# Reordering of the ScalarE and VectorE instruction streams in the expert-phase prologue, with a small scratch-buffer cleanup

A Trainium2 kernel in raw Bass, reviewed for correctness before it was run.

## The reference

~~~python
import math
import jax, jax.numpy as jnp
from jax import lax
import numpy as np
D_MODEL = 1024
BATCH = 1
SEQ = 256
DEPTH = 2
GRID_W = 64
CTX_LEN = 256
N_HEADS = D_MODEL // 128
HEAD_DIM = 64
V_DIM = 2 * HEAD_DIM
QK_WIDTH = N_HEADS * 2 * HEAD_DIM
V_WIDTH = N_HEADS * V_DIM
F_GROUPS = 4
F_WIDTH = D_MODEL // 2
F_GROUP_DIM = F_WIDTH // F_GROUPS
IN_WIDTH = 2 * QK_WIDTH + V_WIDTH + F_WIDTH
Q_BLOCK = 128
ROPE_THETA = 10000.0
ROPE_AXIS_DIM = HEAD_DIM // 2
ROPE_HALF = ROPE_AXIS_DIM // 2
ATTN_SCALE = HEAD_DIM ** -0.5
N_EXPERTS = 16
N_GROUPS = 4
EXPERTS_PER_GROUP = N_EXPERTS // N_GROUPS
TOP_K = 2
D_EXPERT = D_MODEL // 2
EPS = 1e-6
kernel_name = "hybrid_diffattn_fourier_groupmoe_dit"
def rmsnorm(x, g):
    xf = x.astype(jnp.float32)
    y = xf * lax.rsqrt(jnp.mean(xf * xf, axis=-1, keepdims=True) + EPS)
    return (y * g.astype(jnp.float32)).astype(x.dtype)
def ada_chunks(cond, w, b):
    m = jax.nn.silu(cond) @ w + b
    return jnp.split(m, 6, axis=-1)
def modulate(h, shift, scale):
    return h * (1 + scale) + shift
def axial_rope_tables(n_tokens):
    rows = n_tokens // GRID_W
    row = jnp.broadcast_to(jnp.arange(rows)[:, None], (rows, GRID_W)).reshape(-1)
    col = jnp.broadcast_to(jnp.arange(GRID_W)[None, :], (rows, GRID_W)).reshape(-1)
    inv = ROPE_THETA ** (-jnp.arange(ROPE_HALF, dtype=jnp.float32) / ROPE_HALF)
    ang = jnp.concatenate([row[:, None] * inv, col[:, None] * inv], axis=-1)
    return jnp.cos(ang), jnp.sin(ang)
def apply_axial_rope(x, cos, sin):
    S = x.shape[1]
    xs = x.astype(jnp.float32).reshape(*x.shape[:-1], 2, 2, ROPE_HALF)
    x1, x2 = xs[..., 0, :], xs[..., 1, :]
    c = cos.reshape(S, 2, ROPE_HALF)[None, :, None, None]
    s = sin.reshape(S, 2, ROPE_HALF)[None, :, None, None]
    out = jnp.stack([x1 * c - x2 * s, x1 * s + x2 * c], axis=-2)
    return out.reshape(x.shape).astype(x.dtype)
def diff_attend(q, k, v, lam):
    s = jnp.einsum('bqhmd,bkhmd->bhmqk', q, k, preferred_element_type=jnp.float32) * ATTN_SCALE
    p = jax.nn.softmax(s, axis=-1)
    a = p[:, :, 0] - lam * p[:, :, 1]
    o = jnp.einsum('bhqk,bkhe->bqhe', a.astype(v.dtype), v, preferred_element_type=jnp.float32)
    return o.astype(v.dtype)
def fourier_mix(f):
    B, L, _ = f.shape
    fg = f.astype(jnp.float32).reshape(B, L, F_GROUPS, F_GROUP_DIM)
    z = jnp.fft.fftn(fg, axes=(1, 3), norm="ortho").real
    return z.reshape(B, L, F_WIDTH).astype(f.dtype)
def split_proj(u):
    lead = u.shape[:-1]
    q = u[..., :QK_WIDTH].reshape(*lead, N_HEADS, 2, HEAD_DIM)
    k = u[..., QK_WIDTH:2 * QK_WIDTH].reshape(*lead, N_HEADS, 2, HEAD_DIM)
    v = u[..., 2 * QK_WIDTH:2 * QK_WIDTH + V_WIDTH].reshape(*lead, N_HEADS, V_DIM)
    f = u[..., 2 * QK_WIDTH + V_WIDTH:]
    return q, k, v, f
def merge_branches(h, o, f, lam_init, g_subln, w_attn_out, w_four_out, w_gate, b_gate, w_out):
    o = rmsnorm(o, g_subln) * (1.0 - lam_init)
    y_attn = o.reshape(*o.shape[:-2], V_WIDTH) @ w_attn_out
    y_four = fourier_mix(f) @ w_four_out
    gates = jax.nn.sigmoid((h @ w_gate + b_gate).astype(jnp.float32)).astype(h.dtype)
    g_attn, g_four = gates[..., :D_MODEL], gates[..., D_MODEL:]
    return (g_attn * y_attn + g_four * y_four) @ w_out
def token_mixer(h_lat, h_ctx, w_in, lam, lam_init, g_subln, w_attn_out, w_four_out,
                w_gate, b_gate, w_out, cos, sin, with_ctx_out):
    B, S, _ = h_lat.shape
    q_l, k_l, v_l, f_l = split_proj(h_lat @ w_in)
    q_l = apply_axial_rope(q_l, cos, sin)
    k_l = apply_axial_rope(k_l, cos, sin)
    if with_ctx_out:
        q_c, k_c, v_c, f_c = split_proj(h_ctx @ w_in)
    else:
        u_kv = h_ctx @ w_in[:, QK_WIDTH:2 * QK_WIDTH + V_WIDTH]
        k_c = u_kv[..., :QK_WIDTH].reshape(*u_kv.shape[:-1], N_HEADS, 2, HEAD_DIM)
        v_c = u_kv[..., QK_WIDTH:].reshape(*u_kv.shape[:-1], N_HEADS, V_DIM)
    k_all = jnp.concatenate([k_c, k_l], axis=1)
    v_all = jnp.concatenate([v_c, v_l], axis=1)
    n_blk = S // Q_BLOCK
    qb = q_l.reshape(B, n_blk, Q_BLOCK, N_HEADS, 2, HEAD_DIM).swapaxes(0, 1)
    o_l = lax.map(lambda qq: diff_attend(qq, k_all, v_all, lam), qb)
    o_l = o_l.swapaxes(0, 1).reshape(B, S, N_HEADS, V_DIM)
    out_l = merge_branches(h_lat, o_l, f_l, lam_init, g_subln, w_attn_out, w_four_out,
                           w_gate, b_gate, w_out)
    if with_ctx_out:
        o_c = diff_attend(q_c, k_c, v_c, lam)
        out_c = merge_branches(h_ctx, o_c, f_c, lam_init, g_subln, w_attn_out, w_four_out,
                               w_gate, b_gate, w_out)
        return out_l, out_c
    return out_l, None
def moe(h, w_router, b_router, w_e_gate, w_e_up, w_e_down):
    aff = jax.nn.sigmoid(jnp.matmul(h, w_router, preferred_element_type=jnp.float32))
    sel = aff + b_router.astype(jnp.float32)
    group_score = lax.top_k(sel.reshape(-1, N_GROUPS, EXPERTS_PER_GROUP), TOP_K)[0].sum(-1)
    g_idx = jnp.argmax(group_score, axis=-1)
    in_group = (jnp.arange(N_EXPERTS) // EXPERTS_PER_GROUP)[None, :] == g_idx[:, None]
    _, top_idx = lax.top_k(jnp.where(in_group, sel, -jnp.inf), TOP_K)
    w_top = jnp.take_along_axis(aff, top_idx, axis=-1)
    w_top = w_top / jnp.sum(w_top, axis=-1, keepdims=True)
    gates = jnp.einsum('nk,nke->ne', w_top,
                       jax.nn.one_hot(top_idx, N_EXPERTS, dtype=jnp.float32)).astype(h.dtype)
    y = jnp.zeros_like(h)
    for e in range(N_EXPERTS):
        he = jax.nn.silu(h @ w_e_gate[e]) * (h @ w_e_up[e])
        y = y + gates[:, e:e + 1] * (he @ w_e_down[e])
    return y
def setup_inputs(seed: int = 0) -> dict:
    key = jax.random.key(seed)
    ks = jax.random.split(key, 24)
    f32 = jnp.float32
    L, D = DEPTH, D_MODEL
    nrm = lambda k, shape, s: jax.random.normal(k, shape, f32) * s
    return {
        "x": nrm(ks[0], (BATCH, SEQ, D), 1.0),
        "c": nrm(ks[1], (BATCH, D), 1.0),
        "ctx": nrm(ks[2], (BATCH, CTX_LEN, D), 1.0),
        "c_ctx": nrm(ks[3], (D,), 1.0),
        "w_ada": nrm(ks[4], (L, D, 6 * D), 0.5 * D ** -0.5),
        "b_ada": nrm(ks[5], (L, 6 * D), 0.02),
        "g_norm1": 1.0 + nrm(ks[6], (L, D), 0.02),
        "w_in": nrm(ks[7], (L, D, IN_WIDTH), D ** -0.5),
        "lam_qk": nrm(ks[8], (L, 4, HEAD_DIM), 0.1),
        "g_subln": 1.0 + nrm(ks[9], (L, V_DIM), 0.02),
        "w_attn_out": nrm(ks[10], (L, V_WIDTH, D), V_WIDTH ** -0.5),
        "w_four_out": nrm(ks[11], (L, F_WIDTH, D), F_WIDTH ** -0.5),
        "w_gate": nrm(ks[12], (L, D, 2 * D), D ** -0.5),
        "b_gate": nrm(ks[13], (L, 2 * D), 0.02),
        "w_out": nrm(ks[14], (L, D, D), D ** -0.5),
        "g_norm2": 1.0 + nrm(ks[15], (L, D), 0.02),
        "w_router": nrm(ks[16], (D, N_EXPERTS), D ** -0.5),
        "b_router": nrm(ks[17], (N_EXPERTS,), 0.01),
        "w_e_gate": nrm(ks[18], (L, N_EXPERTS, D, D_EXPERT), D ** -0.5),
        "w_e_up": nrm(ks[19], (L, N_EXPERTS, D, D_EXPERT), D ** -0.5),
        "w_e_down": nrm(ks[20], (L, N_EXPERTS, D_EXPERT, D), D_EXPERT ** -0.5),
        "g_final": 1.0 + nrm(ks[21], (D,), 0.02),
    }
def reference(x, c, ctx, c_ctx, w_ada, b_ada, g_norm1, w_in, lam_qk, g_subln, w_attn_out,
              w_four_out, w_gate, b_gate, w_out, g_norm2, w_router, b_router,
              w_e_gate, w_e_up, w_e_down, g_final):
    B, S, D = x.shape
    cos, sin = axial_rope_tables(S)
    for i in range(DEPTH):
        last = i == DEPTH - 1
        lam_init = 0.8 - 0.6 * math.exp(-0.3 * i)
        lp = lam_qk[i].astype(jnp.float32)
        lam = jnp.exp(jnp.sum(lp[0] * lp[1])) - jnp.exp(jnp.sum(lp[2] * lp[3])) + lam_init
        sh1, sc1, ga1, sh2, sc2, ga2 = [m[:, None, :] for m in ada_chunks(c, w_ada[i], b_ada[i])]
        csh1, csc1, cga1, csh2, csc2, cga2 = ada_chunks(c_ctx, w_ada[i], b_ada[i])
        h_l = modulate(rmsnorm(x, g_norm1[i]), sh1, sc1)
        h_c = modulate(rmsnorm(ctx, g_norm1[i]), csh1, csc1)
        out_l, out_c = token_mixer(h_l, h_c, w_in[i], lam, lam_init, g_subln[i], w_attn_out[i],
                                   w_four_out[i], w_gate[i], b_gate[i], w_out[i], cos, sin,
                                   not last)
        x = x + ga1 * out_l
        h2_l = modulate(rmsnorm(x, g_norm2[i]), sh2, sc2)
        if last:
            y = moe(h2_l.reshape(-1, D), w_router, b_router, w_e_gate[i], w_e_up[i], w_e_down[i])
            x = x + ga2 * y.reshape(B, S, D)
        else:
            ctx = ctx + cga1 * out_c
            h2_c = modulate(rmsnorm(ctx, g_norm2[i]), csh2, csc2)
            toks = jnp.concatenate([h2_c, h2_l], axis=1)
            y = moe(toks.reshape(-1, D), w_router, b_router, w_e_gate[i], w_e_up[i],
                    w_e_down[i]).reshape(B, CTX_LEN + S, D)
            ctx = ctx + cga2 * y[:, :CTX_LEN]
            x = x + ga2 * y[:, CTX_LEN:]
    return rmsnorm(x, g_final)
_drawn_inputs = setup_inputs
def setup_inputs(seed=0):
    import zlib
    import numpy as np
    out = dict(_drawn_inputs(seed))
    spreads = {}
    factors = {'g_norm1': 4.028, 'lam_qk': 3.019, 'g_subln': 3.098, 'b_gate': 4.179, 'g_final': 2.75}
    for name, (base, spread) in spreads.items():
        noise = np.random.default_rng([zlib.crc32(name.encode()), seed]).standard_normal(out[name].shape)
        drawn = base * np.exp(spread * noise) if base else spread * noise
        out[name] = __import__('jax').numpy.asarray(drawn.astype(out[name].dtype))
    for name, factor in factors.items():
        out[name] = (out[name] * factor).astype(out[name].dtype)
    return out
~~~

## The kernel before

This version passed the check below.

Parts that the change does not touch are left out, as marked.

~~~python
import math
from contextlib import ExitStack
import numpy as np
import concourse.bass as bass
from concourse import mybir
F32 = mybir.dt.float32
F32R = mybir.dt.float32r
I32 = mybir.dt.int32
U32 = mybir.dt.uint32
ACT = mybir.ActivationFunctionType
ALU = mybir.AluOpType
AX = mybir.AxisListType
P = 128
D = 1024
KT = D // P
T = 512
SEQ = 256
DEPTH = 2
HEADS = 8
HD = 64
FW = D // 2
FG = FW // P
NE = 16
DE = D // 2
KE = DE // P
EPS = 1e-6
ATT_SCALE = HD ** -0.5
BIG = 3.0e38
CK = 2
CW = 512
RAW = 8
SPL = 4
AG = 6 * D // CW
AR = 4 * AG
CPAD = 2 * AR - 4
BANKS = 7
EXP_CHUNKS = 12
CAP = (128, 80)
V_BADA, V_G1, V_G2, V_BG, V_SUB, V_GF, V_C = 0, 48, 56, 64, 80, 81, 89
V_ROWS = 105
C_ID, C_ONE, C_TRI = 0, 128, 256
C_RC, C_RS = 384, 640
C_CD = 896
C_CL, C_SL = 1152, 1664
C_KG, C_KE = 2176, 2180
C_IOTA, C_TOK = 2196, 2324
C_COLS = 2332
def constants():
# ... lines 49 to 53 left out
    tok = np.arange(SEQ)
    d = p % HD
    axis, half, j = d // 32, (d % 32) // 16, d % 16
    inv = 10000.0 ** (-j / 16.0)
# ... lines 58 to 90 left out
def build(nc, x, c, ctx_tok, c_ctx, w_ada, b_ada, g_norm1, w_in, lam_qk, g_subln, w_attn_out,
# ... lines 92 to 103 left out
    KB = 1024
# ... lines 105 to 110 left out
    X = view("x_feat", [P, KT, T], F32, rX)
    E = view("att_e", [P, 2, 2, T], F32, rX)
    A = view("att_a", [P, 2, T], F32, rX + 8 * KB)
    AT = view("att_at", [P, 2, T], F32, rX + 12 * KB)
    Hhi = view("h_hi", [P, KT, T], F32R, rH)
    Hlo = view("h_lo", [P, KT, T], F32R, rH + 16 * KB)
    O = view("o_tok", [P, 4, HEADS, P], F32, rH)
# ... lines 118 to 121 left out
    QK = view("qk", [P, 2 * HEADS, T], F32, rQ)
# ... lines 123 to 138 left out
    V = view("v_tok", [P, 4, D], F32, rV)
    FT = view("f_feat", [P, FG, T], F32, rV)
    osq = view("o_sq", [P, 4, P], F32, rH + 16 * KB)
    ot32 = view("ot32", [P, 2, T], F32, rV)
    sg = view("sg", [P, DE], F32, rV)
    gu = view("gu", [P, DE], F32, rV + 2 * KB)
    he = view("he", [P, DE], F32, rV + 4 * KB)
    hehi = view("he_hi", [P, KE, P], F32R, rV + 6 * KB)
    helo = view("he_lo", [P, KE, P], F32R, rV + 8 * KB)
    hT32 = view("he32", [P, KE, P], F32, rV + 10 * KB)
    G = view("g_four", [P, KT, T], F32, rG)
    GA = view("g_attn", [P, KT, T], F32, rG + 16 * KB)
    Y = view("dft_y", [P, 2, FG, 2, 2 * P], F32, rG + 16 * KB)
    rt = view("rope_t", [P, 2, SEQ], F32, rG + 16 * KB)
    tok0 = view("tok0", [P, 4, D], F32, rG)
    y1 = view("y1", [P, 4, D], F32, rG)
    token_major = view("token_major", [P, 4, D], F32, rH)
    zsq = view("z_sq", [P, 2, D], F32, rH + 16 * KB)
    y2 = view("y2", [P, 4, D], F32, rG + 16 * KB)
    ada_row = [view("ada_row_h", [P, CW], F32, rH + 30 * KB), view("ada_row_v", [P, CW], F32, rV + 8 * KB)]
    ada_row.append(ada_row[0])
    xT32 = view("xT32", [P, KT, P], F32, rG)
    def small(name, shape, dt=F32):
        return view(name, shape, dt, place(int(np.prod(shape[1:])) * 4))
    vrow = view("vrow", [P, P], F32, rV)
    vrow1 = view("vrow1", [P, P], F32, rV + KB)
    vec = [small(f"vec{i}", [P, V_ROWS]) for i in range(DEPTH)]
    mod = [small(f"mod{i}", [P, 48, 2]) for i in range(DEPTH)]
    sc1 = [small(f"sc1_{i}", [P, KT, 2]) for i in range(DEPTH)]
    sc2 = [small(f"sc2_{i}", [P, KT, 2]) for i in range(DEPTH)]
    csig = small("csig", [P, 16])
    csil = small("csil", [P, 16])
    cond = small("cond", [P, KT, CPAD], F32R)
    wr = small("wr", [P, KT, NE])
    brb = small("brb", [P, NE])
    epst = small("epst", [P, 1])
    warmed = small("warmed", [P, 1])
    lamv = view("lamv", [P, 4 * DEPTH, HD], F32, rV + 2 * KB)
    lprod = view("lprod", [P, 2 * DEPTH, HD], F32, rV + 4 * KB)
    lsum = small("lsum", [P, 2 * DEPTH])
    lexp = small("lexp", [P, 2 * DEPTH])
    nlam = small("nlam", [P, DEPTH])
    gsub = small("gsub", [P, 1])
    amax = small("amax", [P, 2, 2])
    aneg = small("aneg", [P, 2, 2])
    asum = small("asum", [P, 2, 2])
    arec = small("arec", [P, 4, 2])
    arec1 = small("arec1", [P, 2])
    zss = small("zss", [P, 3, 2])
    oss = small("oss", [P, 4 * HEADS])
    ostd = small("ostd", [P, 4 * HEADS])
    orin = small("orin", [P, 4 * HEADS])
    r_at = [rV]
    def passing(name, shape, dt=F32):
        o = r_at[0]
        r_at[0] += -(-int(np.prod(shape[1:])) * 4 // 32) * 32
        return view(name, shape, dt, o)
    affT = passing("affT", [P, T])
    aff = passing("aff", [P, 4, NE])
    sel = passing("sel", [P, 4, NE])
    pr = passing("pr", [P, 4, 4, 6])
    gsc = passing("gsc", [P, 4, 4])
    gmx = passing("gmx", [P, 4])
    geq = passing("geq", [P, 4, 4])
    ing = passing("ing", [P, 4, 4])
    msk = passing("msk", [P, 4, NE])
    ta = passing("ta", [P, 4, NE])
    tb = passing("tb", [P, 4, NE])
    tm = passing("tm", [P, 4])
    oh1 = passing("oh1", [P, 4, NE])
    oh2 = passing("oh2", [P, 4, NE])
    asg = passing("asg", [P, 5, NE])
    w12 = passing("w12", [P, 2, 4])
    wsum = passing("wsum", [P, 4])
    gates = small("gates", [P, 2, 4])
    rank = passing("rank", [P, 5, NE])
    cum = passing("cum", [P, 2, NE])
    off = passing("off", [P, 4, NE])
    mrank = passing("mrank", [P, 4, NE])
    start_f = passing("start_f", [P, NE])
    pos = passing("pos", [P, 4, NE])
    loc_f = passing("loc_f", [P, 2, 4])
    loc = small("loc", [P, 2, 4], U32)
    starts = small("starts", [P, NE], I32)
    tokr = small("tokr", [P, 4, 2], F32R)
    ids = small("ids", [P, NE], U32)
    idn = small("idn", [P, 2], U32)
    most_f = passing("most_f", [P, 1])
    most = small("most", [P, 1], I32)
    ps = es.enter_context(nc.psum_tensor("ps", [P, 8, 512], F32))
    ROWS = 2 * T + 4 * P
    xkeep = nc.dram_tensor("xkeep", (P, KT * T), F32).ap()
    hbuf = nc.dram_tensor("hbuf", (T, D), F32).ap()
    hsort = nc.dram_tensor("hsort", (ROWS, D), F32).ap()
    ybuf = nc.dram_tensor("ybuf", (ROWS, D), F32).ap()
    def sem(name):
        return es.enter_context(nc.semaphore(name))
    def per_layer(*names):
        return [[sem(f"{name}_{i}") for i in range(DEPTH)] for name in names]
    raw_in = [sem(f"raw_in{i}") for i in range(RAW)]
    hi_ready, lo_ready, w_used = sem("hi_ready"), sem("lo_ready"), sem("w_used")
    cst_in, cst2_in, tok_in, small_in = sem("cst_in"), sem("cst2_in"), sem("tok_in"), sem("small_in")
    vec_in = [sem("vec0_in"), sem("vec1_in")]
    filled, pad_out = sem("filled"), sem("pad_out")
    tile_done = sem("tile_done")
    free_act, free_dve = sem("free_act"), sem("free_dve")
    dve_chain = sem("dve_chain")
    cond_sig, cond_sil, cond_hi, cond_ready = sem("cond_sig"), sem("cond_sil"), sem("cond_hi"), sem("cond_ready")
    ada_rows = sem("ada_rows")
    mod_a, mod_b = sem("mod_a"), sem("mod_b")
    n_sq, n_squ, n_xn, n_hf, n_hi, n_lo = (sem(f"n_{k}") for k in ("sq", "squ", "xn", "hf", "hi", "lo"))
    norms = {"n1_0": 0, "n2_0": 1, "n1_1": 2, "n2_1": 3}
    x_kept, x_back, roped, z_hi = per_layer("x_kept", "x_back", "roped", "z_hi")
    lam_in, lam_s, lam_e = sem("lam_in"), sem("lam_s"), sem("lam_e")
    a_s, a_neg, a_exp, a_comb, a_tr, a_trc, a_pv, a_oc = (
        sem(f"a_{k}") for k in ("s", "neg", "exp", "comb", "tr", "trc", "pv", "oc"))
    o_ss, o_std, o_nrm, ot_h, ot_l, m_f, m_h, m_l = per_layer(
        "o_ss", "o_std", "o_nrm", "ot_h", "ot_l", "m_f", "m_h", "m_l")
    rt_asg, rt_loc, h_out, e_out, y_free, f_sort = per_layer("rt_asg", "rt_loc", "h_out", "e_out", "y_free", "f_sort")
    picked, e_ids, fetching = sem("picked"), sem("e_ids"), sem("fetching")
    e_in = [sem("e_in_a"), sem("e_in_b")]
    e_xt, e_xh, e_xl, e_sig, e_gu, e_he, e_ht, e_hh, e_hl, e_ya, e_yd = (
        sem(f"e_{k}") for k in ("xt", "xh", "xl", "sig", "gu", "he", "ht", "hh", "hl", "ya", "yd"))
    f_go, f_in, f_dn, f_out, f_pe, f_act, f_dve = per_layer("f_go", "f_in", "f_dn", "f_out", "f_pe", "f_act", "f_dve")
# ... lines 263 to 285 left out
    ADA_A = 16
# ... lines 287 to 295 left out
    ADA_TURN = {("V", 0): 1, ("WA", 1): 2}
# ... lines 297 to 398 left out
    def turned(t, cap):
        return t[:, :, :].rearrange("p (b k) t -> p b k t", k=4)[:, :, :, 0:cap]
    def turned_ps(b0, nb, cap):
        return ps[:, b0:b0 + nb, 0:4 * cap].rearrange("p b (k t) -> p b k t", k=4)
    def spread(ap, shape):
        return ap.to_broadcast(shape)
    def load_vectors(eng, i):
        rows = [(V_C, c[0], 8), (V_C + 8, c_ctx, 8), (V_BADA, b_ada[i], 48), (V_G1, g_norm1[i], 8),
# ... lines 407 to 409 left out
    block = es.enter_context(nc.Block())
    @block.sync
    def _(sp):
        sp.dma_start(cst[:, 0:C_TRI], consts[:, 0:C_TRI]).then_inc(cst_in, 16)
        for s_, src in enumerate((ctx_tok, x)):
            sp.dma_start(tok0[:, 2 * s_:2 * s_ + 2, :], src[0].rearrange("(t p) n -> p t n", p=P)).then_inc(tok_in, 16)
        load_vectors(sp, 0)
        for n in range(ADA_A):
            load(sp, n, w_chunk(w_ada[0], CK * (n % 4), CW * (n // 4)))
        sp.dma_start(cst[:, C_TRI:], consts[:, C_TRI:]).then_inc(cst2_in, 16)
        for i in range(DEPTH):
            if i:
                sp.wait_ge(y_in[3], 32 * i)
            for n, (s, ch) in enumerate(stream_of(i)):
                load(sp, mix0[i] + n, chunk_of(i, s, ch))
            nb = exp0[i]
            def weights(n, w, e, it=None):
                for ch in range(4):
                    k, cc = (ch % 2, ch // 2) if w is w_e_down else (ch, 0)
                    load(sp, n + ch, w_chunk(w[i, e], CK * k, CW * cc), it, 24)
            for e in range(2):
                weights(nb + 8 * e, w_e_gate, e)
                weights(nb + 8 * e + 4, w_e_up, e)
            with sp.Fori(0, NE // 2 - 1) as it:
                for j in range(2):
                    weights(nb + 16 + 12 * j, w_e_down, 2 * it + j, it)
                    weights(nb + 20 + 12 * j, w_e_gate, 2 * it + j + 2, it)
                    weights(nb + 24 + 12 * j, w_e_up, 2 * it + j + 2, it)
            for e in (NE - 2, NE - 1):
                weights(nb + EXP_CHUNKS * NE - 4 * (NE - e), w_e_down, e)
            sp.wait_ge(rt_loc[i], 1)
            over = sp.value_load(most[0:1, 0:1], min_val=0, max_val=T)
            nt = len(tiles[i])
            with sp.If(over > CAP[i]):
                sp.wait_ge(lo_ready, exp0[i] + NE * EXP_CHUNKS)
                with sp.Fori(0, NE) as e:
                    first = sp.value_load(starts[0:1, bass.ds(e, 1)], min_val=0, max_val=2 * T)
                    for r in range(nt):
                        k = e * nt + r
                        sp.wait_ge(f_go[i], k + 1)
                        sp.dma_start(xg[:, 0, :], hsort[bass.ds(first + r * P, P), :]).then_inc(f_in[i], 16)
                        for m, w in enumerate((w_e_gate, w_e_up)):
                            sp.dma_start(raw[:, 4 * m:4 * m + 4, :, :].rearrange("p s k n -> p (s k) n"),
                                         w[i, e].rearrange("(k p) n -> p k n", p=P)).then_inc(f_in[i], 16)
                        sp.wait_ge(f_pe[i], k * 4 + 2)
                        sp.dma_start(raw[:, 0:4, :, :].rearrange("p s k n -> p (s k n)").rearrange("p (k n) -> p k n", n=D),
                                     w_e_down[i, e].rearrange("(k p) n -> p k n", p=P)).then_inc(f_dn[i], 16)
                        sp.wait_ge(f_dve[i], k * 5 + 5)
                        sp.dma_start(ybuf[bass.ds(first + r * P, P), :], ytile[:, 0, :]).then_inc(f_out[i], 16)
                        sp.wait_ge(f_out[i], (k + 1) * 16)
                        sp.sem_inc(f_go[i], 1)
        for t in range(2):
            sp.wait_ge(out_ready, t + 1)
            sp.dma_start(out[0, t * P:(t + 1) * P, :], outt[:, t, :]).then_inc(out_done, 16)
        sp.wait_ge(out_done, 32)
    @block.gpsimd
    def _(pool):
        pool.memset(cond[:, :, :].bitcast(F32), 0.0).then_inc(filled, 1)
        pool.memset(epst[:, :], EPS).then_inc(filled, 1)
        pool.memset(zrow[:, :], 0.0).then_inc(filled, 1)
        load_vectors(pool, 1)
        pool.dma_start(lamv[:, :, :], lam_qk.rearrange("(a l) m d -> a (l m) d", a=1).to_broadcast([P, 4 * DEPTH, HD])).then_inc(lam_in, 16)
        pool.dma_start(wr[:, :, :], w_router.rearrange("(k p) n -> p k n", p=P)).then_inc(small_in, 16)
        pool.dma_start(brb[:, :], b_router.rearrange("(a n) -> a n", a=1).to_broadcast([P, NE])).then_inc(small_in, 16)
        pool.wait_ge(filled, 3)
        pool.wait_ge(n_lo, KT)
        for r in range(T // P, ROWS // P):
            pool.dma_start(hsort[r * P:(r + 1) * P, :], zrow[:, :]).then_inc(pad_out, 16)
        for i in range(DEPTH):
            wait_all_emptied(pool, (i, "n1"))
            pool.wait_ge(roped[i], 1)
            pool.dma_start(xkeep, X[:, :, :].rearrange("p k t -> p (k t)")).then_inc(x_kept[i], 16)
            pool.wait_ge(x_kept[i], 16)
            pool.wait_ge(a_oc, first_item[i] + len(items[i]))
            pool.dma_start(X[:, :, :].rearrange("p k t -> p (k t)"), xkeep).then_inc(x_back[i], 16)
            pool.wait_ge(h_out[i], 16 * len(tiles[i]))
            wait_emptied(pool, (i, "ids", 0))
            pool.sem_inc(y_free[i], 2)
            cap = CAP[i]
            def first_row(e):
                return pool.value_load(starts[0:1, bass.ds(e, 1)], min_val=0, max_val=2 * T)
            def fetch(e, j):
                pool.tensor_copy(idn[0:cap, j:j + 1], ids[0:cap, bass.ds(e, 1)]).then_inc(e_ids, 1)
                pool.wait_ge(e_ids, NE * i + e + 1)
                pool.sem_inc(fetching, 1)
                pool.indirect_dma_start(xg[0:cap, j, :], None, hbuf,
                                        bass.IndirectOffsetOnAxis(ap=idn[0:cap, j:j + 1], axis=0)).then_inc(e_in[j], 16)
            def store(e, j, first=False):
                pool.wait_ge(e_ya, NE * i + e + 1)
                pool.wait_ge(e_yd, NE * i + e + 1)
                if not first:
                    pool.wait_ge(e_out[i], e * 16)
                    pool.sem_inc(y_free[i], 1)
                pool.dma_start(ybuf[bass.ds(first_row(e), cap), :], ytile[0:cap, j, :]).then_inc(e_out[i], 16)
            def refetch(e, j):
                pool.wait_ge(e_xt, NE * i + e - 1)
                fetch(e, j)
            fetch(0, 0)
            fetch(1, 1)
            refetch(2, 0)
            refetch(3, 1)
            wait_emptied(pool, (i, "ids", 3))
            pool.wait_ge(rt_loc[i], 1)
            store(0, 0, first=True)
            with pool.Fori(0, NE // 2 - 2) as it:
                for j in range(2):
                    refetch(2 * it + 4 + j, j)
                    store(2 * it + 1 + j, 1 - j)
            for e in range(NE - 3, NE):
                store(e, e % 2)
            pool.wait_ge(e_out[i], NE * 16)
            over = pool.value_load(most[0:1, 0:1], min_val=0, max_val=T)
            with pool.If(over > CAP[i]):
                if i == 0:
                    pool.wait_ge(pad_out, 16 * (ROWS // P - T // P))
                for t in tiles[i]:
                    pool.dma_start(y1[:, t, :], hbuf[t * P:(t + 1) * P, :]).then_inc(f_sort[i], 16)
                pool.wait_ge(f_sort[i], 16 * len(tiles[i]))
                for s in range(2):
                    for t in tiles[i]:
                        pool.indirect_dma_start(hsort, bass.IndirectOffsetOnAxis(ap=loc[:, s, t:t + 1], axis=0),
                                                y1[:, t, :], None).then_inc(f_sort[i], 16)
                pool.wait_ge(f_sort[i], 48 * len(tiles[i]))
# ... lines 533 to 539 left out
    def _(pe):
# ... lines 541 to 622 left out
        def attention(i):
# ... lines 624 to 627 left out
            for j in range(len(its) + 3):
                if j < len(its):
# ... lines 630 to 632 left out
                    for m_ in range(2):
                        d = slice(m_ * HD, (m_ + 1) * HD)
                        m = pe.matmul(ps[:, 2 * (j % 2) + m_, 0:keys(q)], QK[d, h, q * P:(q + 1) * P],
                                      QK[d, HEADS + h, 0:keys(q)], start=True, stop=True)
# ... lines 637 to 672 left out
        for i in range(DEPTH):
# ... lines 674 to 753 left out
            wait_all_emptied(pe, key)
            nb, cb, cap = exp0[i], NE * i, CAP[i]
            def turn_tokens(e, j):
                pe.wait_ge(e_in[j], (8 * cb + 16) + (e - j) * 8)
# ... lines 758 to 791 left out
            for e in range(2):
                turn_tokens(e, e)
                into_hidden(nb + 8 * e, e, 0)
                if e:
                    turn_hidden(0)
                into_hidden(nb + 8 * e + 4, e, 1)
            with pe.Fori(0, NE // 2 - 1) as it:
                for j in range(2):
                    e = 2 * it + (2 + j)
                    n = nb + 16 + 12 * j
                    turn_tokens(e, j)
                    down(n, 2 * it + j, it)
                    into_hidden(n + 4, e, 0, it)
                    turn_hidden(2 * it + (1 + j))
                    into_hidden(n + 8, e, 1, it)
            n = nb + NE * EXP_CHUNKS - 8
            down(n, NE - 2)
            turn_hidden(NE - 1)
# ... lines 810 to 859 left out
    def _(act):
# ... lines 861 to 998 left out
        for i in range(DEPTH):
            n0 = mix0[i]
            for ch in range(ahead[i]):
                split_hi(act, n0 + ch)
            if i == 0:
                act.wait_ge(mod_a, 1)
            else:
                norm_squares("n1_1", 0, lambda k: (0, "yT", k))
                norm_rms("n1_1", 0)
                act.wait_ge(mod_b, 2)
            norm_apply(f"n1_{i}", 0, lambda k, s: sc1[i][:, k, s:s + 1], lambda k, s: mod[i][:, k, s:s + 1], True,
                       {2 * ch - 1: n0 + ch for ch in range(ahead[i], 4)})
            at_chunk = {n: sc for sc, n in place_of[i].items()}
            for n in range(n0 + 4, exp0[i] + SPL):
                s, ch = at_chunk.get(n - SPL, (None, 0))
                if ch == 3:
                    empty_step(i, s)
                if n - 3 == place_of[i][(("GF", 0), 0)]:
                    dft_channels(i)
                if n - 3 == place_of[i][(("GF", 1), 0)]:
                    dft_tokens(i)
                if n - SPL == place_of[i][(("WA", 0), 0)]:
                    attention(i)
                if n < exp0[i]:
                    split_hi(act, n)
                if n == place_of[i][(("WO", 1), 3)]:
                    norm_squares(f"n2_{i}", col0[i], lambda k: (i, "WO", 0, k), range(4))
            norm_squares(f"n2_{i}", col0[i], lambda k: (i, "WO", k // 4, k % 4), range(4, KT))
            norm_rms(f"n2_{i}", col0[i])
            act.wait_ge(mod_b, 1)
            norm_apply(f"n2_{i}", col0[i], lambda k, s: sc2[i][:, k, s:s + 1], lambda k, s: mod[i][:, 24 + k, s:s + 1], False)
            key = (i, "log")
            warm(ACT.Sigmoid)
            wait_tile(act, key)
            act.activation(affT[0:NE, col0[i]:T], bank(key)[0:NE, col0[i]:T], ACT.Sigmoid).then_inc(free_act, 1)
            for t in tiles[i]:
                for half in range(2):
                    key = (i, "h2", t, half)
                    wait_tile(act, key)
                    act.activation(h2tok[:, t, half * CW:(half + 1) * CW], bank(key), ACT.Copy).then_inc(free_act, 1)
                wait_emptied(act, key)
                act.dma_start(hbuf[t * P:(t + 1) * P, :], h2tok[:, t, :]).then_inc(h_out[i], 16)
            nb, cb, cap = exp0[i], NE * i, CAP[i]
            def tokens_hi(e):
                act.wait_ge(e_xt, cb + e + 1)
                act.activation(turned(xhi, cap), turned_ps(4, 2, cap), ACT.Copy).then_inc(e_xh, 1)
            def splits(n, count, it=None):
                for ch in range(count):
                    split_hi(act, n + ch, it, 24)
            def sigmoid(n, it=None):
                act.wait_ge(w_used, scaled(n, it, 24))
                act.activation(sg[0:cap, :], ps[0:cap, 0, :], ACT.Sigmoid).then_inc(e_sig, 1)
            def hidden_hi(e):
                act.wait_ge(e_ht, cb + e + 1)
                act.activation(turned(hehi, cap), turned_ps(6, 1, cap), ACT.Copy).then_inc(e_hh, 1)
            def result(n, e, j, it=None):
                act.wait_ge(w_used, scaled(n, it, 24))
                act.wait_ge(y_free[i], e + 1)
                act.activation(ytile[0:cap, j, 0:CW], ps[0:cap, 2, :], ACT.Copy).then_inc(e_ya, 1)
            act.wait_ge(w_used, nb)
            splits(nb, 4)
            act.wait_ge(h_out[i], 16 * len(tiles[i]))
            tokens_hi(0)
            splits(nb + 4, 8)
            act.wait_ge(rt_loc[i], 1)
            sigmoid(nb + 4)
            splits(nb + 12, 4)
            tokens_hi(1)
            with act.Fori(0, NE // 2 - 1) as it:
                for j in range(2):
                    n = nb + 16 + 12 * j
                    splits(n, 4, it)
                    sigmoid(n - 4, it)
                    hidden_hi(2 * it + j)
                    splits(n + 4, 4, it)
                    tokens_hi(2 * it + 2 + j)
                    splits(n + 8, 3, it)
                    result(n + 4, 2 * it + j, j, it)
                    splits(n + 11, 1, it)
            n = nb + NE * EXP_CHUNKS - 8
            splits(n, 4)
            sigmoid(n - 4)
            hidden_hi(NE - 2)
            splits(n + 4, 4)
            result(n + 4, NE - 2, 0)
            hidden_hi(NE - 1)
            result(n + 8, NE - 1, 1)
            if i == DEPTH - 1:
                for k in range(1, KT, 2):
                    wait_tile(act, ("last", k))
                    act.activation(token_major[:, k // 2, CW:D], bank(("last", k)), ACT.Copy).then_inc(free_act, 1)
            over = act.value_load(most[0:1, 0:1], min_val=0, max_val=T)
            with act.If(over > CAP[i]):
                with act.Fori(0, NE * len(tiles[i])) as r:
                    act.wait_ge(f_pe[i], r * 4 + 2)
                    act.activation(sg[:, :], ps[:, 0, :], ACT.Sigmoid).then_inc(f_act[i], 1)
                    act.wait_ge(f_dve[i], r * 5 + 5)
        warm(ACT.Sqrt)
        for t in range(2):
            act.wait_ge(y_in[2 + t], 32 * DEPTH)
            act.activation(y1[:, 2 + t, :], y1[:, 2 + t, :], ACT.Identity, scale=gates[:, 0, 2 + t:3 + t]).then_inc(z_first, 1)
        for t in range(2):
            act.wait_ge(z_sum, t + 1)
            act.activation(zsq[:, t, :], y2[:, 2 + t, :], ACT.Square, accum_out=zss[:, 0, t:t + 1]).then_inc(z_ss, 1)
            act.wait_ge(z_ss, t + 1)
            act.activation(zss[:, 1, t:t + 1], zss[:, 0, t:t + 1], ACT.Sqrt, bias=epst[:, 0:1], scale=1.0 / D).then_inc(z_std, 1)
    @block.vector
    def _(dve):
        chain = [0]
        def link(ins):
            chain[0] += 1
            ins.then_inc(dve_chain, 1)
            dve.wait_ge(dve_chain, chain[0])
        def stt(o, a, s, b, op0, op1):
            return dve.scalar_tensor_tensor(out=o, in0=a, scalar=s, in1=b, op0=op0, op1=op1)
        def norm_inverse(name, c0):
            key = {"n1_0": (0, "n1"), "n2_0": (0, "n2"), "n1_1": (1, "n1"), "n2_1": (1, "n2")}[name]
            wait_emptied(dve, key)
            link(dve.reciprocal(rinv[:, c0:T], std[:, c0:T]))
        def norm(name, c0, split, between={}):
            o, os = KT * norms[name], KT * (norms[name] // 2)
            for k in range(KT + 1):
                if k < KT:
                    if k >= 2:
                        dve.wait_ge(n_hf, o + k - 1)
                    dve.tensor_tensor(xn[:, k % 2, c0:T], X[:, k, c0:T], rinv[:, c0:T], ALU.mult).then_inc(n_xn, 1)
                if split and k >= 1:
                    dve.wait_ge(n_hi, os + k)
                    dve.tensor_tensor(Hlo[:, k - 1, :], hf[:, (k - 1) % 2, :], Hhi[:, k - 1, :].bitcast(F32),
# ... lines 1128 to 1330 left out
        for n in range(ADA_A):
            split_lo(dve, n)
            if n == ADA_A // 2:
                dve.wait_ge(lam_in, 16)
                pairs = lamv[:, :, :].rearrange("p (a b) d -> p a b d", b=2)
                link(dve.tensor_tensor(lprod[:, :, :], pairs[:, :, 0, :], pairs[:, :, 1, :], ALU.mult))
                dve.tensor_reduce(lsum[:, :], lprod[:, :, :], AX.X, ALU.add).then_inc(lam_s, 1)
                norm_inverse("n1_0", 0)
        dve.wait_ge(lam_e, 1)
        link(dve.tensor_tensor(nlam[:, :], lexp[:, 1::2], lexp[:, 0::2], ALU.subtract))
        for i in range(DEPTH):
            link(dve.tensor_scalar(nlam[:, i:i + 1], nlam[:, i:i + 1], -lam_init[i], None, ALU.add))
        adaln(0, 0, 0, ADA_A // 4, mod_a)
        for i in range(DEPTH):
            n0 = mix0[i]
            for ch in range(ahead[i]):
                split_lo(dve, n0 + ch)
            if i:
                norm_inverse(f"n1_{i}", 0)
            if i == 0:
                empty_vectors(1)
            norm(f"n1_{i}", 0, True, {2 * ch - 1: n0 + ch for ch in range(ahead[i], 4)})
            at_chunk = {n: sc for sc, n in place_of[i].items()}
            for n in range(n0 + 4, exp0[i] + SPL):
                s, ch = at_chunk.get(n - SPL, (None, 0))
                if ch == 3:
                    empty_step(i, s)
                elif ch == 1 and s == ("WF", 0):
                    empty_step(i, s, 0)
                if n - 3 == place_of[i][(("GF", 1), 0)]:
                    dft_tokens(i)
                if n - SPL == place_of[i][(("WA", 0), 0)]:
                    attention(i)
                for s_, part in ADA_TURN.items():
                    if i == 0 and n - SPL == place_of[0][(s_, 0)]:
                        adaln(part, part - 1, 0 if part == 2 else ADA_A // 4, AG, mod_b)
                if n < exp0[i]:
                    split_lo(dve, n)
            norm_inverse(f"n2_{i}", col0[i])
            norm(f"n2_{i}", col0[i], False)
            route(i)
            experts_tokens(i)
            nb, cb, cap = exp0[i], NE * i, CAP[i]
            def tokens_lo(e):
                dve.wait_ge(e_xh, cb + e + 1)
                dve.tensor_tensor(turned(xlo, cap), turned_ps(4, 2, cap), turned(xhi, cap).bitcast(F32), ALU.subtract).then_inc(e_xl, 1)
            def splits(n, count, it=None):
                for ch in range(count):
                    split_lo(dve, n + ch, it, 24)
            def gated(e):
                dve.wait_ge(e_sig, cb + e + 1)
                dve.tensor_tensor(gu[0:cap, :], ps[0:cap, 0, :], sg[0:cap, :], ALU.mult).then_inc(e_gu, 1)
            def hidden(n, e, it=None):
                dve.wait_ge(w_used, scaled(n, it, 24))
                dve.wait_ge(e_gu, cb + e + 1)
                dve.tensor_tensor(he[0:cap, :], ps[0:cap, 1, :], gu[0:cap, :], ALU.mult).then_inc(e_he, 1)
            def hidden_lo(e):
                dve.wait_ge(e_hh, cb + e + 1)
                dve.tensor_tensor(turned(helo, cap), turned_ps(6, 1, cap), turned(hehi, cap).bitcast(F32), ALU.subtract).then_inc(e_hl, 1)
            def result(n, e, j, it=None):
                dve.wait_ge(w_used, scaled(n, it, 24))
                dve.wait_ge(y_free[i], e + 1)
                dve.tensor_copy(ytile[0:cap, j, CW:D], ps[0:cap, 3, :]).then_inc(e_yd, 1)
            tokens_lo(0)
            places(i)
            splits(nb + 4, 8)
            gated(0)
            splits(nb + 12, 4)
            hidden(nb + 8, 0)
            tokens_lo(1)
            with dve.Fori(0, NE // 2 - 1) as it:
                for j in range(2):
                    n = nb + 16 + 12 * j
                    splits(n, 4, it)
                    gated(2 * it + 1 + j)
                    hidden_lo(2 * it + j)
                    splits(n + 4, 4, it)
                    hidden(n, 2 * it + 1 + j, it)
                    tokens_lo(2 * it + 2 + j)
                    splits(n + 8, 3, it)
                    result(n + 4, 2 * it + j, j, it)
                    splits(n + 11, 1, it)
            n = nb + NE * EXP_CHUNKS - 8
            splits(n, 4)
            gated(NE - 1)
            hidden_lo(NE - 2)
            splits(n + 4, 4)
            hidden(n, NE - 1)
            result(n + 4, NE - 2, 0)
            hidden_lo(NE - 1)
            result(n + 8, NE - 1, 1)
            if i == DEPTH - 1:
                for k in range(0, KT, 2):
                    wait_tile(dve, ("last", k))
                    dve.tensor_copy(token_major[:, k // 2, 0:CW], bank(("last", k))).then_inc(free_dve, 1)
            over = dve.value_load(most[0:1, 0:1], min_val=0, max_val=T)
            with dve.If(over > CAP[i]):
                with dve.Fori(0, NE * len(tiles[i])) as r:
                    dve.wait_ge(f_pe[i], r * 4 + 1)
                    dve.tensor_copy(xT32[:, :, :].rearrange("p k t -> p (k t)"),
                                    ps[:, 4:6, :].rearrange("p b n -> p (b n)")).then_inc(f_dve[i], 1)
                    dve.wait_ge(f_act[i], r + 1)
                    dve.tensor_tensor(gu[:, :], ps[:, 0, :], sg[:, :], ALU.mult).then_inc(f_dve[i], 1)
                    dve.wait_ge(f_dve[i], r * 5 + 2)
                    dve.tensor_tensor(he[:, :], ps[:, 1, :], gu[:, :], ALU.mult).then_inc(f_dve[i], 1)
                    dve.wait_ge(f_pe[i], r * 4 + 3)
                    dve.tensor_copy(hT32[:, :, :].rearrange("p k t -> p (k t)"), ps[:, 6, :]).then_inc(f_dve[i], 1)
                    dve.wait_ge(f_pe[i], r * 4 + 4)
                    dve.tensor_copy(ytile[:, 0, :], ps[:, 2:4, :].rearrange("p b n -> p (b n)")).then_inc(f_dve[i], 1)
            if i == DEPTH - 1:
                continue
            for t in tiles[i]:
                dve.wait_ge(y_in[t], 32 * (i + 1 if t >= 2 else 1))
                link(dve.tensor_scalar(y1[:, t, :], y1[:, t, :], gates[:, 0, t:t + 1], None, ALU.mult))
                stt(y2[:, t, :], y2[:, t, :], gates[:, 1, t:t + 1], y1[:, t, :], ALU.mult, ALU.add).then_inc(y_sum[i], 1)
            parts = [p for p in streams if p[0] >= col0[i]]
            for k in range(KT):
                key = (i, "yT", k)
                wait_tile(dve, key)
                for a_, b_, cd in parts:
                    m = stt(X[:, k, a_:b_], bank(key)[:, a_:b_], mod[i][:, 40 + k, cd:cd + 1], X[:, k, a_:b_],
                            ALU.mult, ALU.add)
                m.then_inc(free_dve, 1)
        wait_all_emptied(dve, ("last", KT - 1))
        for t in range(2):
            z = y2[:, 2 + t, :]
            dve.wait_ge(z_first, t + 1)
            link(stt(z, z, gates[:, 1, 2 + t:3 + t], y1[:, 2 + t, :], ALU.mult, ALU.add))
            link(dve.tensor_tensor(z, z, token_major[:, 2, :], ALU.mult))
            dve.tensor_tensor(z, z, token_major[:, t, :], ALU.add).then_inc(z_sum, 1)
        for t in range(2):
# ... lines 1462 to 1465 left out
_INS = ["x", "c", "ctx", "c_ctx", "w_ada", "b_ada", "g_norm1", "w_in", "lam_qk", "g_subln", "w_attn_out",
        "w_four_out", "w_gate", "b_gate", "w_out", "g_norm2", "w_router", "b_router", "w_e_gate", "w_e_up",
        "w_e_down", "g_final"]
def kernel(**inputs):
# ... lines 1470 to 1473 left out
    for name in _INS:
        a = np.ascontiguousarray(inputs[name])
        arrays[f"in_{name}"] = a
        args.append(nc.dram_tensor(f"in_{name}", a.shape, mybir.dt.from_np(a.dtype), kind="ExternalInput").ap())
    arrays["in_consts"] = constants()
    args.append(nc.dram_tensor("in_consts", (P, C_COLS), F32, kind="ExternalInput").ap())
    o = nc.dram_tensor("out_x", (1, SEQ, D), F32, kind="ExternalOutput").ap()
# ... lines 1481 to 1484 left out
~~~

## The change

The edit shortens the start of each layer's expert phase. VectorE splits three more weight chunks before it computes the routing places, so TensorE can keep consuming weights meanwhile. Both engines prepare the second expert's tokens before splitting that expert's up-projection weights, so its gate matmuls can start sooner. The scratch tile `gmx` is dropped and one long DMA line is wrapped.

~~~diff
--- before.py
+++ after.py
@@ -197,9 +197,8 @@
     aff = passing("aff", [P, 4, NE])
     sel = passing("sel", [P, 4, NE])
     pr = passing("pr", [P, 4, 4, 6])
     gsc = passing("gsc", [P, 4, 4])
-    gmx = passing("gmx", [P, 4])
     geq = passing("geq", [P, 4, 4])
     ing = passing("ing", [P, 4, 4])
     msk = passing("msk", [P, 4, NE])
     ta = passing("ta", [P, 4, NE])
@@ -467,9 +466,10 @@
         pool.memset(cond[:, :, :].bitcast(F32), 0.0).then_inc(filled, 1)
         pool.memset(epst[:, :], EPS).then_inc(filled, 1)
         pool.memset(zrow[:, :], 0.0).then_inc(filled, 1)
         load_vectors(pool, 1)
-        pool.dma_start(lamv[:, :, :], lam_qk.rearrange("(a l) m d -> a (l m) d", a=1).to_broadcast([P, 4 * DEPTH, HD])).then_inc(lam_in, 16)
+        pool.dma_start(lamv[:, :, :], lam_qk.rearrange("(a l) m d -> a (l m) d", a=1)
+                       .to_broadcast([P, 4 * DEPTH, HD])).then_inc(lam_in, 16)
         pool.dma_start(wr[:, :, :], w_router.rearrange("(k p) n -> p k n", p=P)).then_inc(small_in, 16)
         pool.dma_start(brb[:, :], b_router.rearrange("(a n) -> a n", a=1).to_broadcast([P, NE])).then_inc(small_in, 16)
         pool.wait_ge(filled, 3)
         pool.wait_ge(n_lo, KT)
@@ -1058,13 +1058,14 @@
             act.wait_ge(w_used, nb)
             splits(nb, 4)
             act.wait_ge(h_out[i], 16 * len(tiles[i]))
             tokens_hi(0)
-            splits(nb + 4, 8)
+            splits(nb + 4, 4)
             act.wait_ge(rt_loc[i], 1)
             sigmoid(nb + 4)
+            splits(nb + 8, 4)
+            tokens_hi(1)
             splits(nb + 12, 4)
-            tokens_hi(1)
             with act.Fori(0, NE // 2 - 1) as it:
                 for j in range(2):
                     n = nb + 16 + 12 * j
                     splits(n, 4, it)
@@ -1391,14 +1392,16 @@
                 dve.wait_ge(w_used, scaled(n, it, 24))
                 dve.wait_ge(y_free[i], e + 1)
                 dve.tensor_copy(ytile[0:cap, j, CW:D], ps[0:cap, 3, :]).then_inc(e_yd, 1)
             tokens_lo(0)
+            splits(nb + 4, 3)
             places(i)
-            splits(nb + 4, 8)
+            splits(nb + 7, 1)
             gated(0)
+            splits(nb + 8, 4)
+            tokens_lo(1)
+            hidden(nb + 8, 0)
             splits(nb + 12, 4)
-            hidden(nb + 8, 0)
-            tokens_lo(1)
             with dve.Fori(0, NE // 2 - 1) as it:
                 for j in range(2):
                     n = nb + 16 + 12 * j
                     splits(n, 4, it)
~~~

## The check

The check is the build for the chip, then a run in the instruction-level simulator with its race detector on. The run must end, and the outputs must be finite and agree with the reference within bounds. The ways it can end:

A. it passes
B. a data race: two accesses to the same memory (SBUF, PSUM or DRAM) that nothing orders, a PSUM bank conflict among them
C. a semaphore race: a wait that different increments can meet, or an increment or clear that is not ordered with a wait and can change what the wait sees
D. deadlock or hang: instructions wait on each other for ever, whether the build finds the cycle, the simulator stops, or the run times out
E. NaN or inf turns up in an output or on the way
F. wrong values: finite, but they differ from the reference by more than the check allows
G. a read of memory that was never written or still holds another tile's data, or an access out of bounds
H. the build refuses the kernel: no space, an operand or instruction that the hardware rules do not allow, or a check of the builder such as low-precision accumulation
I. the chip stops the program with an error

## The review, before the run

The shown TensorE order is the fixed point: turn_tokens(0), chunks nb..nb+3 into bank 0, nb+4..nb+7 into bank 1, turn_tokens(1), nb+8..11 into bank 0, turn_hidden(0), nb+12..15 into bank 1. The bodies of `split_hi`, `split_lo`, `into_hidden`, `turn_hidden`, `route` and `places` are not shown, so some waits are inferred from the version that passed.

**Deadlock, ring depth.** The old ScalarE stream ran `splits(nb + 12, 4)` before `tokens_hi(1)`. Chunk nb+8 cannot be consumed before the second expert's tokens exist. So nb+15 had to be split with `w_used` no higher than nb+8, which means the split ring holds at least eight chunks here. The loop agrees: `result(n + 4, ...)` sits just before the split of n+11, which needs `w_used` of n+4. The new order needs less of the ring.

**Deadlock, step by step.**
- VectorE's first three splits need `hi_ready` up to nb+7. ScalarE issues `splits(nb + 4, 4)` before `act.wait_ge(rt_loc[i], 1)`, so no cycle forms with `places`.
- `places(i)` used to run straight after `tokens_lo(0)`, so its inputs are already available.
- `sigmoid(nb + 4)` needs `rt_loc` and `w_used` of nb+4. Neither depends on chunk nb+7 or later.
- `gated(0)` needs `e_sig`. VectorE's `splits(nb + 8, 4)` then needs ScalarE's splits, which follow the sigmoid.
- `tokens_hi(1)` needs `e_xt` of cb+2. TensorE reaches that after chunk nb+7, whose low half is split right after `places`.
- `hidden(nb + 8, 0)` needs `w_used` of nb+8 and `e_gu` of cb+1, both earlier. turn_hidden(0) can then proceed.

**Counts.** ScalarE still splits 4+4+4+4 chunks and VectorE 3+1+4+4 after its first four. Both enter the loop at nb+16. `e_xh`, `e_xl`, `e_sig`, `e_gu` and `e_he` are each raised as often as before.

**`xhi` and `xlo` reuse.** `tokens_hi(1)` overwrites `xhi` earlier in the stream, but still behind `act.wait_ge(e_xt, cb + e + 1)`. That increment follows expert 0's last matmul in TensorE order, and the Trainium skill's TensorE page says matmuls complete in program order. `tokens_lo(0)` finished reading before those matmuls could start.

**PSUM.** Bank 0 is rewritten for expert 1 only after `gated(0)`, which still precedes `tokens_lo(1)` on VectorE. Bank 1 is the doubtful one, because `tokens_lo(1)` now precedes `hidden(nb + 8, 0)`. A TensorE wait on `e_xl` alone would no longer cover that read. TensorE runs turn_hidden(0) before writing bank 1 again, and that step consumes `he`, so it has to wait for `e_he`. Banks 4 and 5 pass from TensorE to ScalarE to VectorE through `e_xt`, `e_xh` and `e_xl`.

**`sg`, `gu`, `he`.** `sg` overlays `affT`, and ScalarE still waits on `rt_loc` before writing it. `gu` and `he` overlay the routing scratch. `gated(0)` waits on `e_sig`, hence on `rt_loc`, before writing. Sigmoid 1 needs `w_used` of nb+12, which is after `gated(0)` read `sg`.

**Scratch shift.** Removing `gmx` moves everything from `geq` onward down 32 bytes. `pos` becomes rV+5856..6112, `loc_f` 6112..6144 and `most_f` 6144..6176. `loc_f` now lies in `he` instead of `hehi`, and `most_f` stays in `hehi`. Both are consumed inside `places`, before either overlay is written. Alignment stays at 32 bytes and nothing grows.

**Outside readers.** GpSimd, SP and ScalarE read `loc`, `starts` and `most` behind `rt_loc`, so a later `places` only delays them. GpSimd's gathers depend on the ids tiles, emptied earlier. The wrapped `lamv` DMA is the same expression.

**Numerics.** No arithmetic changes.

**Least trust.** The deletion of `gmx`: a use in the unshown routing code would be a name error at build. It looks like removal of a dead name, since `tm` has the same shape and can hold the maximum. Next is the bank 1 ordering through the unshown turn_hidden wait.

Chances: A 0.88, B 0.04, C 0.01, D 0.03, E 0.005, F 0.01, G 0.005, H 0.02, I 0.00.

Forecast: A

## The result

The version failed with a data race.

~~~text
RaceCondition: Single-core race (core 0)
WRITE(gu_86) without proper synchronization with prior op READ(gu_86) which is DVE instruction #633, but this WRITE is only synchronized with DVE instructions through #632.
Prior Instruction I-11825 : DVE TensorTensor wait:S[e_gu]>=1 out=[dt.float32@he_87_set:[[512, 128], [1, 512]]] in=[dt.float32@ps_set+512:[[4096, 128], [1, 512]], dt.float32@gu_86_set:[[512, 128], [1, 512]]] op=AluOpType.mult  update:S[e_he]++1
Current Instruction I-11862 : DVE TensorTensor wait:S[e_sig]>=R[DVE_tmp_11859] out=[dt.float32@gu_86_set:[[512, 128], [1, 512]]] in=[dt.float32@ps_set:[[4096, 128], [1, 512]], dt.float32@sg_85_set:[[512, 128], [1, 512]]] op=AluOpType.mult  update:S[e_gu]++1
~~~

## The repair

A later version passed the same check. Against the failing version:

~~~diff
--- before.py
+++ after.py
@@ -1372,37 +1372,39 @@
             route(i)
             experts_tokens(i)
             nb, cb, cap = exp0[i], NE * i, CAP[i]
             def tokens_lo(e):
                 dve.wait_ge(e_xh, cb + e + 1)
                 dve.tensor_tensor(turned(xlo, cap), turned_ps(4, 2, cap), turned(xhi, cap).bitcast(F32), ALU.subtract).then_inc(e_xl, 1)
             def splits(n, count, it=None):
                 for ch in range(count):
                     split_lo(dve, n + ch, it, 24)
-            def gated(e):
+            def gated(e, first=False):
+                if not first:
+                    dve.wait_ge(e_he, cb + e)
                 dve.wait_ge(e_sig, cb + e + 1)
                 dve.tensor_tensor(gu[0:cap, :], ps[0:cap, 0, :], sg[0:cap, :], ALU.mult).then_inc(e_gu, 1)
             def hidden(n, e, it=None):
                 dve.wait_ge(w_used, scaled(n, it, 24))
                 dve.wait_ge(e_gu, cb + e + 1)
                 dve.tensor_tensor(he[0:cap, :], ps[0:cap, 1, :], gu[0:cap, :], ALU.mult).then_inc(e_he, 1)
             def hidden_lo(e):
                 dve.wait_ge(e_hh, cb + e + 1)
                 dve.tensor_tensor(turned(helo, cap), turned_ps(6, 1, cap), turned(hehi, cap).bitcast(F32), ALU.subtract).then_inc(e_hl, 1)
             def result(n, e, j, it=None):
                 dve.wait_ge(w_used, scaled(n, it, 24))
                 dve.wait_ge(y_free[i], e + 1)
                 dve.tensor_copy(ytile[0:cap, j, CW:D], ps[0:cap, 3, :]).then_inc(e_yd, 1)
             tokens_lo(0)
             splits(nb + 4, 3)
             places(i)
             splits(nb + 7, 1)
-            gated(0)
+            gated(0, first=True)
             splits(nb + 8, 4)
             tokens_lo(1)
             hidden(nb + 8, 0)
             splits(nb + 12, 4)
             with dve.Fori(0, NE // 2 - 1) as it:
                 for j in range(2):
                     n = nb + 16 + 12 * j
                     splits(n, 4, it)
                     gated(2 * it + 1 + j)
~~~

## Which parts matter

Each of these was run through the same check:

- only the part of the repair at lines 1381 to 1381 (from `def gated(e):`) of the failing version: passed the check

## Why

The race is on `gu`, between two VectorE instructions. The reader is `hidden(nb + 8, 0)` in the prologue, and the writer is `gated(2 * it + 1 + j)` in the loop.

The message identifies both. The prior instruction waits on `S[e_gu]>=1`. That is `cb + e + 1` with `cb` = 0 and `e` = 0, so it is expert 0 of layer 0. The current instruction compares `e_sig` with a register, so it lies inside the `Fori`. The first such write after the read is at `it` = 0, `j` = 0, which is `gated(1)`.

`gated` has one wait, `dve.wait_ge(e_sig, cb + e + 1)`. Nothing in it names the completion of the previous expert's `hidden`. Any ordering that `gated` itself brings has to arrive through the chain behind `e_sig`:

1. `gated(1)` needs `e_sig` of 2, raised by ScalarE's first sigmoid in the loop, `sigmoid(n - 4, it)` with `n` = nb+16.
2. That sigmoid waits for `w_used` at nb+12, so chunks nb+8 to nb+11 have been consumed.
3. Those matmuls use `xlo` of expert 1. TensorE must therefore have waited for `e_xl` from `tokens_lo(1)`. Its wait is left out above, so this step is inferred.
4. The low halves of nb+8 to nb+11 come from VectorE splits that stand before `tokens_lo(1)`.

The latest VectorE instruction that this chain reaches is `tokens_lo(1)`. The checker credits everything VectorE issued up to that instruction.

Before the change, the order was `hidden(nb + 8, 0)` and then `tokens_lo(1)`. Reaching `tokens_lo(1)` therefore also covered the read of `gu`. That cover was incidental.

After the change, `tokens_lo(1)` comes directly before `hidden(nb + 8, 0)`. The chain stops one instruction short. This fits the message exactly: the write is synchronized through #632, and the read is #633.

TensorE consumes expert 0's `he` in turn_hidden(0), which stands after chunks nb+8 to nb+11. `e_he` is therefore not in the chain behind this `e_sig`. The splits of nb+12 to nb+19 lie between the two instructions, and their waits did not reach #633 either.

Inside the loop the old order survives: `hidden(n, 2 * it + 1 + j, it)` precedes `tokens_lo(2 * it + 2 + j)`. Later trips, and `gated(NE - 1)` after the loop, are still covered by the same kind of chain. Only the prologue lost its cover. The same swap also stands in layer 1's prologue, but the run stopped before showing it.

The repair adds `dve.wait_ge(e_he, cb + e)` to `gated`. `hidden(e - 1)` raises `e_he` to `cb + e` when it completes, so the write of `gu` now waits for the actual reader. That `hidden` stands earlier in VectorE's own stream, so the wait cannot form a cycle. This is a cure and no mere silencing of the check, and it holds for every trip without relying on where `tokens_lo` stands.

The run of parts decides what is needed: the edit at `def gated(e):` alone passed. The `gated(0, first=True)` call is not needed. Without it, `gated(0)` waits for `e_he` at 0 in layer 0 and at 16 in layer 1, both already due from earlier instructions.

Restoring `hidden(nb + 8, 0)` before `tokens_lo(1)` should also bring the old cover back (not run). The edits of the change were not run one by one. The message points only at the swap; nothing ties the `gmx` deletion, the wrapped DMA line or the `places` move to the race.

## On a chip

Harm on a chip looks unlikely: the VectorE queue is in order, and eight `split_lo` calls stand between the read of `gu` and its overwrite. The Trainium skill's page "VectorE: DVE Perf Modes" reports stale results for same-engine read-after-write with no semaphore, and says one intervening VectorE op removes it. It reports no measurement of write-after-read, so this rests on inference.

## The review in hindsight

The review forecast A and gave a data race 0.04. The step that failed is the paragraph on "`sg`, `gu`, `he`". It checked `gated(0)` against the routing scratch, then wrote: "Sigmoid 1 needs `w_used` of nb+12, which is after `gated(0)` read `sg`." That closes `sg`. The matching question for `gu`, what orders `gated(1)`'s write after `hidden(nb + 8, 0)`'s read, was never asked. The review named no wait for that pair.

The printed code hints that its author did not take program order on VectorE as enough, though the examples below guard reads after writes. `hidden` waits on `e_gu`, which VectorE itself raises. `link` waits on `dve_chain` after each linked instruction. The fallback path waits for `f_dve` at `r * 5 + 2` before reading `gu`. `gated` has no such wait for the previous `hidden`.

The review did hold the right idea for another buffer: "A TensorE wait on `e_xl` alone would no longer cover that read." The same sentence applied to `gu` gives the fault, because `e_sig` for expert 1 reaches back only to `tokens_lo(1)`. Its answer for PSUM bank 1, through turn_hidden(0), is consistent with the repaired version passing.

## What to carry to other kernels

When two instructions on one engine are swapped, list every semaphore chain that ends at the one moved earlier and ask which accesses it used to cover by position. A buffer rewritten by its own engine needs waits that reach its readers, or, for readers on that same engine, a wait or an explicit drain; here the checker did not accept program order for a write after a read. If the cover comes from an unrelated instruction that merely follows the reader, wait on the reader's own semaphore instead. Check the first loop trip against the prologue separately, since the loop body may keep an order that the prologue has lost.
